# A change to a kernel

A Trainium2 kernel in Tile for eight cores. Each change is traced through the code before it is run; then its result is given, and at the end why.

## The inputs

From the reference program:

~~~python
D_MODEL = 1024
BATCH = 1
SEQ = 256
DEPTH = 1
MIX_WIDTH = D_MODEL
MOBA_WIDTH = MIX_WIDTH // 2
MOBA_HEAD_DIM = 64
MOBA_HEADS = MOBA_WIDTH // MOBA_HEAD_DIM
MOBA_BLOCK = 256
MOBA_TOPK = 3
QUERY_CHUNK = 128
GDN_WIDTH = MIX_WIDTH - MOBA_WIDTH
GDN_HEAD_DIM = 128
GDN_HEADS = GDN_WIDTH // GDN_HEAD_DIM
GDN_CONV = 4
GDN_CHUNK = 64
IN_SPLITS = (MOBA_WIDTH,) * 4 + (GDN_WIDTH,) * 4 + (GDN_HEADS, GDN_HEADS)
IN_WIDTH = sum(IN_SPLITS)
RMS_EPS = 1e-6
NEG_INF = -1e30
kernel_name = "hymba_moba_gated_deltanet_sandwich"
_drawn_inputs = setup_float32
def setup_float32(seed: int = 0) -> dict:
    key = jax.random.key(0)
    ks = jax.random.split(key, 9)
    f32 = jnp.float32
    x = jax.random.normal(ks[0], (BATCH, SEQ, D_MODEL), f32)
    norm_pre_w = 1.0 + 0.05 * jax.random.normal(ks[1], (DEPTH, D_MODEL), f32)
    w_in = jax.random.normal(ks[2], (DEPTH, D_MODEL, IN_WIDTH), f32) * D_MODEL ** -0.5
    conv_w = jax.random.normal(ks[3], (DEPTH, GDN_CONV, 3 * GDN_WIDTH), f32) * GDN_CONV ** -0.5
    a_log = jnp.log(jax.random.uniform(ks[4], (DEPTH, GDN_HEADS), f32, minval=1.0, maxval=16.0))
    dt = jnp.exp(jax.random.uniform(ks[5], (DEPTH, GDN_HEADS), f32,
                                    minval=math.log(1e-3), maxval=math.log(1e-1)))
    dt_bias = dt + jnp.log(-jnp.expm1(-dt))
    gdn_norm_w = 1.0 + 0.05 * jax.random.normal(ks[6], (DEPTH, GDN_HEAD_DIM), f32)
    w_out = jax.random.normal(ks[7], (DEPTH, MIX_WIDTH, D_MODEL), f32) * MIX_WIDTH ** -0.5
    norm_post_w = 1.0 + 0.05 * jax.random.normal(ks[8], (DEPTH, D_MODEL), f32)
    return {"x": x, "norm_pre_w": norm_pre_w, "w_in": w_in, "conv_w": conv_w,
            "a_log": a_log, "dt_bias": dt_bias, "gdn_norm_w": gdn_norm_w,
            "w_out": w_out, "norm_post_w": norm_post_w}
def setup_float32(seed=0):
    import zlib
    import numpy as np
    out = dict(_drawn_inputs(seed))
    spreads = {}
    factors = {}
    for name, (base, spread) in spreads.items():
        noise = np.random.default_rng([zlib.crc32(name.encode()), seed]).standard_normal(out[name].shape)
        drawn = base * np.exp(spread * noise) if base else spread * noise
        out[name] = __import__('jax').numpy.asarray(drawn.astype(out[name].dtype))
    for name, factor in factors.items():
        out[name] = (out[name] * factor).astype(out[name].dtype)
    return out
def setup_inputs():
    return {k: jnp.asarray(v).astype(jnp.bfloat16) for k, v in setup_float32(0).items()}
~~~

## The kernel

This version passes the check below.

~~~python
import ml_dtypes
from concourse import mybir
import concourse.bass as bass
from concourse.libnrt import get_dma_mask_from_physical, logical_to_physical_core_id
from concourse.replica_groups import CoreAddress
F32 = mybir.dt.float32
BF = mybir.dt.bfloat16
FP = mybir.dt.float16
ACT = mybir.ActivationFunctionType
ALU = mybir.AluOpType
AX = mybir.AxisListType
E = mybir.EngineType
SC = 0.125
EPS = 1e-6
EPSK = EPS * SC * SC
def input_shard_spec():
    return {}
def route(arm, r):
    lg = arm.logical - arm.logical % 8 + r
    ph = logical_to_physical_core_id(lg, arm.node_id_4)
    peer = CoreAddress.from_physical(ph)
    mask = get_dma_mask_from_physical(logical_to_physical_core_id(arm.logical, arm.node_id_4), ph)
    bits = [i for i in range(16) if mask >> i & 1][:8]
    assert len(bits) == 8
    return peer.pnc, peer.rid, sum(1 << i for i in bits)
def kernel(tc, ins, outs):
    nc = tc.nc
    V, S, G, T = nc.vector, nc.scalar, nc.gpsimd, nc.tensor
    x = ins["x"][0]
    w_in = ins["w_in"][0].rearrange("(p k) n -> p k n", k=8)
    w_out = ins["w_out"][0]
    out = outs[0][0]
    with tc.sbuf_pool(name="sb", bufs=1) as sb, tc.psum_pool(name="ps", bufs=8) as ps, tc.manual_schedule(engines={E.Activation, E.PE, E.DVE, E.Pool, E.SP}):
        cnt = [0]
        def st(shape, dtype, name):
            cnt[0] += 1
            return sb.tile(shape, dtype, name=f"{name}_{cnt[0]}")
        def pt(shape, dtype=F32):
            return ps.tile(shape, dtype, name="ps", tag="ps")
        S.preload_act_table_set("natural_log_exp_and_others")
        xt = [st([128, 1024], BF, "x") for _ in range(2)]
        wpre = st([128, 8], BF, "wpre")
        for b in range(2):
            nc.sync.dma_start(out=xt[b][:], in_=x[b * 128:(b + 1) * 128])
            if b == 0:
                nc.sync.dma_start(out=wpre[:], in_=ins["norm_pre_w"][0].rearrange("(p k) -> p k", k=8))
        cw = st([48, 128], BF, "cw")
        nc.sync.dma_start(out=cw[:], in_=ins["conv_w"][0].rearrange("t (s c) -> (t s) c", c=128))
        wab = st([128, 8, 8], BF, "wab")
        nc.sync.dma_start(out=wab[:], in_=w_in[:, :, 4096:4104])
        C = {}
        idf = C["idf"] = st([128, 128], F32, "idf")
        zb = C["zb"] = st([128, 512], BF, "zb")
        V.memset(zb[:], 0.0)
        G.memset(idf[:], 0.0)
        G.affine_select(out=idf[:], in_=idf[:], pattern=[[-1, 128]], compare_op=ALU.not_equal, fill=1.0, base=0, channel_multiplier=1)
        actA = st([128, 8, 32], BF, "actA")
        actB = st([128, 8, 32], BF, "actB")
        fin = st([128, 8, 256], BF, "fin")
        ob = st([128, 256], BF, "ob")
        XR = {"q": st([128, 256], FP, "xq"), "z": st([128, 256], BF, "xz")}
        with tc.collective(replica_groups=[list(range(8))], shared_outs=[actA[:], actB[:], fin[:], XR["q"][:], XR["z"][:]], sems=8) as cc:
            rA, rB, rX, rZ, *rF = cc.sems
            ad = st([128, 2, 4], BF, "ad")
            nc.gpsimd.dma_start(out=ad[:, 0], in_=ins["a_log"].broadcast_to([128, 4]))
            nc.gpsimd.dma_start(out=ad[:, 1], in_=ins["dt_bias"].broadcast_to([128, 4]))
            gnw = C["gnw"] = st([128, 1], BF, "gnw")
            nc.gpsimd.dma_start(out=gnw[:], in_=ins["gdn_norm_w"].rearrange("o p -> p o"))
            gnw32 = C["gnw32"] = st([128, 1], F32, "gnw32")
            onef = C["onef"] = st([128, 128], F32, "onef")
            V.memset(onef[:], 1.0)
            idb = C["idb"] = st([128, 128], BF, "idb")
            V.tensor_copy(out=idb[:], in_=idf[:])
            eps = C["eps"] = st([128, 1], F32, "eps")
            V.memset(eps[:], EPS)
            hlf = C["hlf"] = st([128, 2], F32, "hlf")
            V.memset(hlf[:], -0.5)
            onh = C["onh"] = st([128, 1], FP, "onh")
            V.memset(onh[:], 1.0)
            KAP = 128.0 * 128.0 * EPS
            khi = float(ml_dtypes.bfloat16(KAP))
            rn = C["rn"] = st([128, 2, 128], BF, "rn")
            V.memset(rn[:, 0], khi)
            V.memset(rn[:, 1], KAP - khi)
            oneb = C["oneb"] = st([128, 128], BF, "oneb")
            V.memset(oneb[:], 1.0)
            e5 = C["e5"] = st([128, 1], F32, "e5")
            V.memset(e5[:], 128.0 * EPS * EPSK)
            r32 = st([128, 32], F32, "r32")
            V.tensor_reduce(out=r32[:], in_=idf[:].rearrange("p (j t) -> p t j", j=4), axis=AX.X, op=ALU.add)
            m4 = st([128, 4, 32], F32, "m4")
            V.tensor_copy(out=m4[:], in_=r32[:].unsqueeze(1).to_broadcast([128, 4, 32]))
            sl8 = st([128, 8], F32, "sl8")
            for h in range(8):
                V.memset(sl8[:, h:h + 1], 8.0 * 2.0 ** -(h + 1))
            pw = pt([128, 512])
            for i in range(5):
                T.matmul(out=pw[:], lhsT=zb[:, 0:128], rhs=zb[:], start=True, stop=True)
            pxt = [pt([128, 4, 128], BF) for _ in range(4)]
            pc = pt([128, 48], BF)
            for b in range(2):
                for k in range(8):
                    T.transpose(out=pxt[2 * b + k // 4][:, k % 4], in_=xt[b][:].rearrange("t (p k) -> t k p", k=8)[:, k], identity=idb[:])
            T.transpose(out=pc[:], in_=cw[:], identity=idb[0:48, 0:48])
            pid = nc.partition_id()
            pid = nc.s_assert_within(nc.snap(pid), 0, 7)
            hd = nc.s_assert_within(nc.snap(pid & 3), 0, 3)
            off1 = nc.s_assert_within(nc.snap(2048 + pid * 128), 2048, 2944)
            off2 = nc.s_assert_within(nc.snap(512 + pid * 128 + (pid >> 2) * 2048), 512, 3456)
            W = {nm: st([128, 8, 128], BF, "w" + nm) for nm in "12gqvz"}
            nc.scalar.dma_start(out=W["1"][:], in_=w_in[:, :, bass.ds(off1, 128)])
            nc.sync.dma_start(out=W["2"][:], in_=w_in[:, :, bass.ds(off2, 128)])
            io = st([128, 256], F32, "io")
            G.iota(io[:], pattern=[[1, 256]], base=0, channel_multiplier=0, allow_small_or_imprecise_dtypes=True)
            wout = st([128, 8, 1024], BF, "wout")
            xr = st([128, 256], BF, "xr")
            wpost = st([128, 256], BF, "wpost")
            def load_wout(i):
                nc.sync.dma_start(out=wout[:, 2 * i:2 * i + 2], in_=w_out[256 * i:256 * (i + 1)].rearrange("(c p) n -> p c n", p=128))
            def load_rest():
                nc.sync.dma_start(out=xr[:], in_=x[bass.ds(pid * 32, 32)].rearrange("t (j f) -> j t f", j=4))
                nc.sync.dma_start(out=wpost[:], in_=ins["norm_post_w"][0].rearrange("(j f) -> j f", j=4).unsqueeze(1).to_broadcast([4, 32, 256]))
            sl = st([128, 2], F32, "sl")
            V.tensor_copy(out=sl[:], in_=sl8[:].rearrange("p (h j) -> p h j", j=2)[:, bass.ds(hd, 1)].rearrange("p o j -> p (o j)"))
            bias = C["bias"] = st([128, 2, 2, 256], BF, "bias")
            C["io"], C["sl"] = io, sl
            PN = {nm: st([128, 260], FP, "pn" + nm) for nm in "12gqvz"}
            for nm in "12":
                V.memset(PN[nm][:, 0:4], 0.0)
            idh = C["idh"] = st([128, 128], FP, "idh")
            V.tensor_copy(out=idh[:], in_=idf[:])
            nidh = C["nidh"] = st([128, 128], FP, "nidh")
            V.tensor_scalar(out=nidh[:], in0=idf[:], scalar1=-1.0, scalar2=None, op0=ALU.mult)
            xT = st([128, 8, 256], BF, "xT")
            ss = st([128, 2], F32, "ss")
            scr = st([128, 1024], BF, "scr")
            for b in range(2):
                S.activation(out=scr[:], in_=xt[b][:], func=ACT.Square, accum_out=ss[:, b:b + 1])
            cwT = C["cwT"] = st([128, 2, 4], F32, "cwT")
            for b in range(2):
                for h in range(2):
                    V.tensor_tensor(out=xT[:, 4 * h:4 * h + 4, b * 128:(b + 1) * 128], in0=pxt[2 * b + h][:], in1=wpre[:, 4 * h:4 * h + 4].unsqueeze(2).to_broadcast([128, 4, 128]), op=ALU.mult)
            for i, o in ((0, pid), (1, hd + 8)):
                V.tensor_scalar(out=cwT[:, i], in0=pc[:].rearrange("p (t a) -> p t a", a=12)[:, :, bass.ds(o, 1)].rearrange("p t o -> p (t o)"), scalar1=SC, scalar2=None, op0=ALU.mult)
            rstd = st([128, 2], F32, "rstd")
            rsh = st([128, 2, 2], BF, "rsh")
            lr = st([128, 2], F32, "lr")
            S.activation(out=lr[:], in_=ss[:], func=ACT.Ln, scale=1.0 / 1024, bias=eps[:])
            S.activation(out=rsh[:, 0], in_=lr[:], func=ACT.Exp, scale=-0.5)
            S.activation(out=rstd[:], in_=lr[:], func=ACT.Exp, scale=-0.5)
            G.tensor_tensor(out=rsh[:, 1], in0=rstd[:], in1=rsh[:, 0], op=ALU.subtract)
            u1 = C["u1"] = st([128, 4, 128], BF, "u1")
            G.memset(u1[:], 1.0)
            G.affine_select(out=u1[:, 0:2], in_=u1[:, 0:2], pattern=[[0, 2], [1, 128]], compare_op=ALU.is_ge, fill=0.0, base=0, channel_multiplier=-1)
            mU = C["mU"] = st([128, 128], BF, "mU")
            G.affine_select(out=mU[:], in_=zb[:, 0:128], pattern=[[1, 128]], compare_op=ALU.is_gt, fill=-1e30, base=0, channel_multiplier=-1)
            bc = st([128, 256], F32, "bc")
            dgs = C["dgs"] = st([128, 2, 4, 128], BF, "dgs")
            pr = {}
            def make_bc():
                pb = pt([128, 256])
                for w in range(2):
                    for b in range(2):
                        T.matmul(out=pb[:, b * 128:b * 128 + 128], lhsT=rsh[:, w, b:b + 1].to_broadcast([128, 128]), rhs=idb[:], start=(w == 0 and b == 0), stop=(w == 1 and b == 1))
                S.copy(out=bc[:], in_=pb[:])
            def diag_conv(eng, si):
                for t in range(4):
                    eng.tensor_scalar(out=dgs[:, si, t], in0=idb[:], scalar1=cwT[:, si, t:t + 1], scalar2=None, op0=ALU.mult)
            def proj(nm, ks=range(8), ts=slice(0, 256)):
                if nm not in pr:
                    pr[nm] = pt([128, 256])
                for k in ks:
                    T.matmul(out=pr[nm][:, ts], lhsT=W[nm][:, k], rhs=xT[:, k, ts], start=(k == 0), stop=(k == 7))
            def norm(nm):
                V.tensor_tensor(out=PN[nm][:, 4:260], in0=pr[nm][:], in1=bc[:], op=ALU.mult)
            def keep_warm(n=512):
                p = pt([128, 512])
                T.matmul(out=p[:, 0:n], lhsT=zb[:, 0:128], rhs=zb[:, 0:n], start=True, stop=True)
            C["keep_warm"] = keep_warm
            def gates_mm(p):
                for b in range(2):
                    for k in range(8):
                        T.matmul(out=p[:, b], lhsT=xT[:, k, b * 128:(b + 1) * 128], rhs=wab[:, k], start=(k == 0), stop=(k == 7))
            cv = C["cv"] = {}
            def conv(nm, si):
                p = cv[nm] = pt([128, 256])
                for t in range(4):
                    T.matmul(out=p[:], lhsT=dgs[:, si, t], rhs=PN[nm][:, 1 + t:257 + t], start=(t == 0), stop=(t == 3))
            def sigmoid(out, in_, scale):
                S.activation(out=out, in_=in_, func=ACT.Exp, scale=-scale)
                S.activation(out=out, in_=out, func=ACT.Ln, bias=1.0)
                S.activation(out=out, in_=out, func=ACT.Exp, scale=-1.0)
            actT = st([128, 256], BF, "actT")
            a2a = "R p (S t) -> S p R t"
            pid4 = pid < 4
            pms = []
            def out_proj(act, first):
                if first:
                    pms.append(pt([128, 256]))
                pm = pms[-1]
                for c in (range(0, 4) if first else range(4, 8)):
                    for j in range(4):
                        T.matmul(out=pm[32 * j:32 * j + 32], lhsT=act[:, c], rhs=wout[:, c, 256 * j:256 * j + 256], start=(c == 0), stop=(c == 7))
            def tail():
                cc.wait_inc(rB, 16, acquire=[actB[:]])
                out_proj(actB, False)
                pm = pms[-1]
                s2 = st([128, 1], F32, "s2")
                scr2 = st([128, 256], BF, "scr2")
                S.activation(out=scr2[:], in_=pm[:], func=ACT.Square, accum_out=s2[:])
                t1 = st([128, 256], F32, "t1")
                V.tensor_tensor(out=t1[:], in0=pm[:], in1=wpost[:], op=ALU.mult)
                p2 = pt([128, 1])
                T.matmul(out=p2[:], lhsT=m4[:].rearrange("p j t -> p (j t)"), rhs=s2[:], start=True, stop=True)
                r_ = st([128, 1], F32, "r_")
                S.activation(out=r_[:], in_=p2[:], func=ACT.Ln, scale=1.0 / 1024, bias=eps[:])
                S.activation(out=r_[:], in_=r_[:], func=ACT.Exp, scale=-0.5)
                parts = [(slice(32 * j, 32 * j + 32), rF[j]) for j in range(4)]
                V.scalar_tensor_tensor(out=ob[:], in0=t1[:], scalar=r_[:], in1=xr[:], op0=ALU.mult, op1=ALU.add)
                for hp, rr in parts:
                    inc = cc.remote_dma_broadcast_einops(fin[hp], ob[hp], remote_sem=rr, repeat="R p f -> S p R f")
                for hp, rr in parts:
                    cc.wait_inc(rr, inc, acquire=[fin[hp]])
                for j in range(4):
                    nc.sync.dma_start(out=out.rearrange("(r t) f -> t r f", r=8)[:, :, 256 * j:256 * j + 256], in_=fin[32 * j:32 * j + 32])
            def send_a(src):
                assert cc.remote_dma_broadcast_einops(actA[:], src, remote_sem=rA, rearrange=a2a) == 16
            def send_b(src):
                assert cc.remote_dma_broadcast_einops(actB[:], src, remote_sem=rB, rearrange=a2a) == 16
            def wait_a():
                cc.wait_inc(rA, 16, acquire=[actA[:]])
            def send_partner(xs, zs):
                for arm in tc.SwitchCoreId([E.Pool], n=128):
                    pnc, rid, mask = route(arm, (arm.logical % 8 + 4) % 8)
                    for dst, src, sem in ((XR["q"], xs, rX), (XR["z"], zs, rZ)):
                        cc.remote_dma(dst[:], src[:], remote_sem=sem, pid=pnc, routing_id=rid, dma_engine_mask=mask)
            def wait_partner():
                for nm, sem in (("q", rX), ("z", rZ)):
                    cc.wait_inc(sem, 8, acquire=[XR[nm][:]])
            C.update(send_a=send_a, send_b=send_b, wait_a=wait_a, send_partner=send_partner, wait_partner=wait_partner, out_proj=out_proj, wout=wout, actA=actA, load_wout=load_wout, load_rest=load_rest, w_in=w_in, W=W, hd=hd, pid=pid, XR=XR, nc=nc)
            with tc.If(pid4) as cmp:
                attention(nc, st, pt, C, proj, norm, make_bc, sigmoid, conv, diag_conv, PN, actT)
                tail()
            with cmp.Else():
                pr.clear()
                gdn(nc, st, pt, C, proj, norm, make_bc, sigmoid, conv, gates_mm, diag_conv, PN, actT, rstd, ad, hd)
                tail()
def attention(nc, st, pt, C, proj, norm, make_bc, sigmoid, conv, diag_conv, PN, actT):
    V, S, G, T = nc.vector, nc.scalar, nc.gpsimd, nc.tensor
    idb, idh, bias = C["idb"], C["idh"], C["bias"]
    W, w_in = C["W"], C["w_in"]
    for nm, off in (("q", 0), ("g", 3584), ("v", 1024), ("z", 1536)):
        nc.sync.dma_start(out=W[nm][:], in_=w_in[:, :, bass.ds(C["hd"] * 128 + off, 128)])
    C["load_rest"]()
    blk = [slice(0, 128), slice(128, 256)]
    units = [(h, b) for b in range(2) for h in range(2)]
    proj("1", ts=blk[0])
    make_bc()
    proj("1", ts=blk[1])
    diag_conv(V, 0)
    norm("1")
    for h, b in units:
        n = 128 * (b + 1)
        V.tensor_scalar(out=bias[:, h, b, 0:n], in0=C["io"][:, 0:n], scalar1=C["sl"][:, h:h + 1], scalar2=None, op0=ALU.mult)
        G.affine_select(out=bias[:, h, b, 0:n], in_=bias[:, h, b, 0:n], pattern=[[-1, n]], compare_op=ALU.is_ge, fill=-1e30, base=128 * b, channel_multiplier=1)
    V.tensor_copy(out=C["gnw32"][:], in_=C["gnw"][:])
    conv("1", 0)
    proj("2")
    norm("2")
    sq = st([128, 256], F32, "sq")
    xs = st([128, 256], FP, "xs")
    sigmoid(sq[:], C["cv"]["1"][:], 1.0 / SC)
    V.tensor_tensor(out=xs[:], in0=C["cv"]["1"][:], in1=sq[:], op=ALU.mult)
    ss = []
    for h, b in units:
        n = 128 * (b + 1)
        p = pt([128, 256])
        T.matmul(out=p[:, 0:n], lhsT=idb[:], rhs=bias[:, h, b, 0:n], start=True, stop=False)
        ss.append(p)
    proj("q")
    norm("q")
    V.memset(C["wout"][0:1, 0, 0:1], 0.0)
    for i in range(2):
        C["load_wout"](i)
    for i, (h, b) in enumerate(units):
        hp = slice(64 * h, 64 * h + 64)
        n = 128 * (b + 1)
        T.matmul(out=ss[i][:, 0:n], lhsT=PN["q"][hp, 4 + 128 * b:132 + 128 * b], rhs=PN["2"][hp, 4:4 + n], start=False, stop=True)
    proj("g")
    mx = st([128, 4], F32, "mx")
    nm = st([128, 4], F32, "nm")
    sm = st([128, 4], F32, "sm")
    rs = st([128, 4], F32, "rs")
    dg = st([128, 4, 128], BF, "dg")
    Pm = [st([128, 256], BF, "Pm") for _ in range(4)]
    def rowmax(i):
        V.tensor_reduce(out=mx[:, i:i + 1], in_=ss[i][:, 0:128 * (units[i][1] + 1)], axis=AX.X, op=ALU.max)
    def expo(i):
        n = 128 * (units[i][1] + 1)
        V.tensor_scalar(out=nm[:, i:i + 1], in0=mx[:, i:i + 1], scalar1=-0.125, scalar2=None, op0=ALU.mult)
        S.activation(out=Pm[i][:, 0:n], in_=ss[i][:, 0:n], func=ACT.Exp, scale=0.125, bias=nm[:, i:i + 1], accum_out=sm[:, i:i + 1])
    rowmax(0)
    rowmax(1)
    expo(0)
    rowmax(2)
    expo(1)
    rowmax(3)
    expo(2)
    norm("g")
    expo(3)
    thz = st([128, 256], F32, "thz")
    zs = st([128, 256], BF, "zs")
    sigmoid(thz[:], PN["g"][:, 4:260], 1.0)
    proj("v")
    for i in range(4):
        V.reciprocal(out=rs[:, i:i + 1], in_=sm[:, i:i + 1])
        if i == 1:
            norm("v")
        if i % 2:
            for j in (i - 1, i):
                V.tensor_scalar(out=dg[:, j], in0=idb[:], scalar1=rs[:, j:j + 1], scalar2=None, op0=ALU.mult)
    vn = st([128, 2, 128], FP, "vn")
    pv = pt([128, 2, 128], FP)
    proj("z")
    PT = [st([128, 2, 128], BF, "PT") for _ in range(4)]
    sz = st([128, 256], BF, "sz")
    tz = st([128, 256], F32, "tz")
    V.scalar_tensor_tensor(out=zs[:], in0=thz[:], scalar=C["gnw32"][:], in1=PN["g"][:, 4:260], op0=ALU.mult, op1=ALU.mult)
    V.memset(C["wout"][0:1, 4, 0:1], 0.0)
    for i in (2, 3):
        C["load_wout"](i)
    norm("z")
    C["send_partner"](xs, zs)
    C["send_b"](C["zb"][:, 0:256])
    for i, (h, b) in enumerate(units):
        pT = pt([128, 2, 128])
        for s in range(b + 1):
            T.matmul(out=pT[:, s], lhsT=Pm[i][:, 128 * s:128 * s + 128], rhs=dg[:, i], start=True, stop=True)
        if i == 1:
            for s in range(2):
                T.transpose(out=pv[:, s], in_=PN["v"][:, 4 + s * 128:4 + (s + 1) * 128], identity=idh[:])
            S.activation(out=tz[:], in_=PN["z"][:, 4:260], func=ACT.Exp, scale=-1.0)
        S.copy(out=PT[i][:, 0:b + 1], in_=pT[:, 0:b + 1])
    for _ in range(5):
        C["keep_warm"]()
    S.activation(out=tz[:], in_=tz[:], func=ACT.Ln, bias=1.0)
    S.copy(out=vn[:], in_=pv[:])
    S.activation(out=tz[:], in_=tz[:], func=ACT.Exp, scale=-1.0)
    V.tensor_tensor(out=sz[:], in0=tz[:], in1=PN["z"][:, 4:260], op=ALU.mult)
    for b in range(2):
        o = pt([128, 128])
        for h in range(2):
            hp = slice(64 * h, 64 * h + 64)
            for s in range(b + 1):
                T.matmul(out=o[hp, :], lhsT=vn[:, s, hp], rhs=PT[2 * b + h][:, s], start=(s == 0), stop=(s == b))
        V.tensor_tensor(out=actT[:, 128 * b:128 * b + 128], in0=o[:], in1=sz[:, 128 * b:128 * b + 128], op=ALU.mult)
    C["send_a"](actT[:])
    for _ in range(6):
        C["keep_warm"]()
    C["wait_a"]()
    C["out_proj"](C["actA"], True)
    for _ in range(2):
        C["keep_warm"](256)
def gdn(nc, st, pt, C, proj, norm, make_bc, sigmoid, conv, gates_mm, diag_conv, PN, actT, rstd, ad, hd):
    V, S, G, T = nc.vector, nc.scalar, nc.gpsimd, nc.tensor
    idb, idh, nidh, u1, hlf, onh, zb, rn, oneb, e5 = (C[k] for k in ("idb", "idh", "nidh", "u1", "hlf", "onh", "zb", "rn", "oneb", "e5"))
    keep_warm, cv, XR = C["keep_warm"], C["cv"], C["XR"]
    blk = [slice(0, 128), slice(128, 256)]
    for i in range(4):
        C["load_wout"](i)
    C["load_rest"]()
    nea = st([128, 4], F32, "nea")
    S.activation(out=nea[:], in_=ad[:, 0], func=ACT.Exp)
    proj("1", ts=blk[0])
    make_bc()
    proj("1", ts=blk[1])
    pa = pt([128, 2, 8])
    gates_mm(pa)
    dgs, cwT = C["dgs"], C["cwT"]
    dth = st([128, 1], F32, "dth")
    V.tensor_copy(out=dth[:], in_=ad[:, 1, bass.ds(hd, 1)])
    nnea = st([128, 1], F32, "nnea")
    V.tensor_scalar(out=nnea[:], in0=nea[:, bass.ds(hd, 1)], scalar1=-1.0, scalar2=None, op0=ALU.mult)
    def diag(eng, si, t):
        eng.tensor_scalar(out=dgs[:, si, t], in0=idb[:], scalar1=cwT[:, si, t:t + 1], scalar2=None, op0=ALU.mult)
    for t in range(3):
        diag(V, 0, t)
    norm("1")
    y4 = st([128, 2, 2], F32, "y4")
    V.tensor_tensor(out=y4[:], in0=pa[:].rearrange("p b (a h) -> p a b h", a=2)[:, :, :, bass.ds(hd, 1)].rearrange("p a b o -> p a (b o)"), in1=rstd[:].unsqueeze(1).to_broadcast([128, 2, 2]), op=ALU.mult)
    diag(V, 0, 3)
    diag_conv(G, 1)
    C["send_a"](zb[:, 0:256])
    ay = st([128, 2], F32, "ay")
    beta = st([128, 2], F32, "beta")
    S.activation(out=ay[:], in_=y4[:, 1], func=ACT.Abs, bias=dth[:])
    S.activation(out=beta[:], in_=y4[:, 0], func=ACT.Exp, scale=-1.0)
    S.activation(out=ay[:], in_=ay[:], func=ACT.Exp, scale=-1.0)
    conv("1", 0)
    sk = st([128, 256], F32, "sk")
    S.activation(out=sk[:, blk[0]], in_=cv["1"][:, blk[0]], func=ACT.Exp, scale=-1.0 / SC)
    S.activation(out=ay[:], in_=ay[:], func=ACT.Ln, bias=1.0)
    S.activation(out=sk[:, blk[1]], in_=cv["1"][:, blk[1]], func=ACT.Exp, scale=-1.0 / SC)
    for kw in (dict(func=ACT.Ln, bias=1.0), dict(func=ACT.Exp, scale=-1.0)):
        for b in range(2):
            S.activation(out=sk[:, blk[b]], in_=sk[:, blk[b]], **kw)
    y = st([128, 2], F32, "y")
    V.tensor_scalar(out=y[:], in0=y4[:, 1], scalar1=dth[:], scalar2=0.0, op0=ALU.add, op1=ALU.max)
    V.tensor_scalar(out=y[:], in0=y[:], scalar1=nnea[:], scalar2=None, op0=ALU.mult)
    g = st([128, 2], F32, "g")
    gs = st([128, 2, 2], BF, "gs")
    V.tensor_scalar(out=beta[:], in0=beta[:], scalar1=1.0, scalar2=None, op0=ALU.add)
    V.scalar_tensor_tensor(out=g[:], in0=ay[:], scalar=nnea[:], in1=y[:], op0=ALU.mult, op1=ALU.add)
    V.scalar_tensor_tensor(out=gs[:, 0], in0=ay[:], scalar=nnea[:], in1=y[:], op0=ALU.mult, op1=ALU.add)
    V.reciprocal(out=beta[:], in_=beta[:])
    V.tensor_tensor(out=gs[:, 1], in0=g[:], in1=gs[:, 0], op=ALU.subtract)
    proj("2")
    norm("2")
    pg = pt([128, 2])
    pb = [pt([128, 128]) for _ in range(2)]
    kx = pt([128, 2, 128])
    for b in range(2):
        T.matmul(out=pb[b][:], lhsT=idb[:], rhs=C["mU"][:], start=True, stop=False)
    def gbc(out, w, b, cols, start, stop):
        T.matmul(out=out, lhsT=gs[:, w, b:b + 1].to_broadcast([128, 128]), rhs=u1[:, cols], start=start, stop=stop)
    for w in range(2):
        T.matmul(out=pg[:], lhsT=u1[:, 0], rhs=gs[:, w], start=(w == 0), stop=False)
        T.matmul(out=pg[:, 1:2], lhsT=u1[:, 2], rhs=gs[:, w, 0:1], start=False, stop=(w == 1))
        gbc(pb[0][:], w, 0, 0, False, w == 1)
        gbc(pb[1][:], w, 0, 2, False, False)
        gbc(pb[1][:], w, 1, 0, False, w == 1)
    nGc = st([128, 2], F32, "nGc")
    V.tensor_scalar(out=nGc[:], in0=pg[:], scalar1=-1.0, scalar2=None, op0=ALU.mult)
    DS = st([128, 3, 128], F32, "DS")
    for b in range(2):
        S.activation(out=DS[:, 2 * b], in_=pb[b][:], func=ACT.Exp, bias=nGc[:, b:b + 1])
    K = st([128, 256], FP, "Xk")
    k2 = st([128, 256], FP, "k2")
    for b in range(2):
        V.tensor_tensor(out=K[:, blk[b]], in0=cv["1"][:, blk[b]], in1=sk[:, blk[b]], op=ALU.mult)
    for b in range(2):
        V.tensor_tensor(out=k2[:, blk[b]], in0=K[:, blk[b]], in1=K[:, blk[b]], op=ALU.mult)
    kk = [pt([128, 128]) for _ in range(2)]
    for b in range(2):
        T.matmul(out=kk[b][:], lhsT=K[:, blk[b]], rhs=K[:, blk[b]], start=True, stop=True)
    cv["2"] = pt([128, 256])
    def conv_v(ts):
        for t in ts:
            T.matmul(out=cv["2"][:], lhsT=dgs[:, 1, t], rhs=PN["2"][:, 1 + t:257 + t], start=(t == 0), stop=(t == 3))
    conv_v((0, 1))
    psk = pt([128, 2])
    for b in range(2):
        T.matmul(out=psk[:, b:b + 1], lhsT=k2[:, blk[b]], rhs=onh[:], start=True, stop=True)
    T.matmul(out=kx[:, 0], lhsT=K[:, blk[0]], rhs=K[:, blk[1]], start=True, stop=True)
    Qm = [st([128, 128], FP, "Qm") for _ in range(2)]
    Pm = [st([128, 128], FP, "Pm") for _ in range(2)]
    sse = st([128, 2], F32, "sse")
    rc = st([128, 2], F32, "rc")
    c = st([128, 2], F32, "c")
    V.tensor_tensor(out=Qm[0][:], in0=kk[0][:], in1=DS[:, 0], op=ALU.mult)
    V.tensor_tensor(out=Qm[1][:], in0=kk[1][:], in1=DS[:, 2], op=ALU.mult)
    V.tensor_scalar(out=sse[:], in0=psk[:], scalar1=EPSK, scalar2=None, op0=ALU.add)
    V.reciprocal(out=rc[:], in_=sse[:])
    ptq = [pt([128, 128], FP) for _ in range(2)]
    for b in range(2):
        T.transpose(out=ptq[b][:], in_=Qm[b][:], identity=idh[:])
    conv_v((2, 3))
    for w in range(2):
        gbc(kx[:, 1], w, 0, 2, w == 0, False)
        gbc(kx[:, 1], w, 1, 0, False, w == 1)
    for b in range(2):
        V.tensor_scalar(out=Pm[b][:], in0=ptq[b][:], scalar1=rc[:, b:b + 1], scalar2=beta[:, b:b + 1], op0=ALU.mult, op1=ALU.mult)
    V.tensor_tensor(out=c[:], in0=beta[:], in1=rc[:], op=ALU.mult)
    nc1 = st([128, 1], F32, "nc1")
    V.tensor_scalar(out=nc1[:], in0=c[:, 1:2], scalar1=-1.0, scalar2=None, op0=ALU.mult)
    sv = st([128, 256], F32, "sv")
    S.activation(out=sv[:], in_=cv["2"][:], func=ACT.Exp, scale=-1.0 / SC)
    S.activation(out=sv[:], in_=sv[:], func=ACT.Ln, bias=1.0)
    XT = [st([128, 128], FP, "XT") for _ in range(2)]
    for b in range(2):
        G.tensor_copy(out=XT[b][:], in_=idh[:])
    Qx = st([128, 128], FP, "Qx")
    rho = st([128, 2], F32, "rho")
    G.tensor_tensor(out=rho[:], in0=sse[:], in1=hlf[:], op=ALU.pow)
    br = st([128, 2], F32, "br")
    G.tensor_tensor(out=br[:], in0=rho[:], in1=beta[:], op=ALU.mult)
    G.tensor_scalar(out=br[:], in0=br[:], scalar1=1.0 / SC, scalar2=None, op0=ALU.mult)
    for b in range(2):
        G.tensor_tensor(out=DS[:, 2 * b], in0=DS[:, 2 * b], in1=C["idf"][:], op=ALU.add)
    r = st([128, 2, 128], FP, "r")
    SQ = st([128, 3, 128], FP, "SQ")
    q2 = st([128, 256], BF, "q2")
    Q, sz = XR["q"], XR["z"]
    Xv = st([128, 256], FP, "Xv")
    nN = st([128, 128], FP, "nN")
    def update_x(it, P, dve=False):
        n = 128 - (1 << it)
        for b in range(2):
            px = pt([128, 128])
            T.matmul(out=px[0:n], lhsT=idh[:, 0:n], rhs=XT[b][:] if it else idh[:], start=True, stop=False)
            T.matmul(out=px[0:n], lhsT=P[b][:, 0:n], rhs=XT[b][:] if it else nidh[:], start=False, stop=True)
            if b and dve:
                V.tensor_copy(out=XT[b][0:n], in_=px[0:n])
            else:
                S.copy(out=XT[b][0:n], in_=px[0:n])
    Po = None
    for it in range(6):
        n = 128 - (1 << it)
        m = 128 - (2 << it)
        Pn = [st([128, 128], FP, "Pm") for _ in range(2)]
        Qn = [st([128, 128], FP, "Qm") for _ in range(2)]
        for b in range(2):
            if it < 5 or b == 1:
                pp = pt([128, 128])
                T.matmul(out=pp[:, 0:m], lhsT=Qm[b][0:n, :], rhs=Pm[b][0:n, 0:m], start=True, stop=True)
                V.tensor_scalar(out=Pn[b][:, 0:m], in0=pp[:, 0:m], scalar1=c[:, b:b + 1], scalar2=None, op0=ALU.mult)
            if it < 5 or b == 0:
                pq = pt([128, 128])
                lo = 0 if it < 5 else 64
                T.matmul(out=pq[0:m, lo:], lhsT=Pm[b][0:n, 0:m], rhs=Qm[b][0:n, lo:], start=True, stop=True)
                S.copy(out=Qn[b][0:m, lo:], in_=pq[0:m, lo:])
        if it == 0:
            S.activation(out=sv[:], in_=sv[:], func=ACT.Exp, scale=-1.0)
        if it == 2:
            S.activation(out=DS[:, 1], in_=kx[:, 1], func=ACT.Exp, bias=nGc[:, 0:1])
        if it:
            update_x(it - 1, Po, it == 2)
        if it == 1:
            V.tensor_tensor(out=Xv[:], in0=cv["2"][:], in1=sv[:], op=ALU.mult)
        if it == 2:
            pv = pt([128, 2, 128], FP)
            for b in range(2):
                T.transpose(out=pv[:, b], in_=Xv[:, blk[b]], identity=idh[:])
        if it == 3:
            V.tensor_tensor(out=r[:], in0=pv[:], in1=br[:].unsqueeze(2).to_broadcast([128, 2, 128]), op=ALU.mult)
            C["wait_partner"]()
            sq = pt([128, 3, 128])
            T.matmul(out=sq[:, 0:2].rearrange("p a t -> p (a t)"), lhsT=K[:, blk[0]], rhs=Q[:], start=True, stop=True)
            T.matmul(out=sq[:, 2], lhsT=K[:, blk[1]], rhs=Q[:, blk[1]], start=True, stop=True)
            G.tensor_tensor(out=q2[:], in0=Q[:], in1=Q[:], op=ALU.mult)
        if it == 4:
            V.tensor_tensor(out=Qx[:], in0=kx[:, 0], in1=DS[:, 1], op=ALU.mult)
        Po, Pm, Qm = Pm, Pn, Qn
    pr0 = pt([128, 128])
    T.matmul(out=pr0[64:128], lhsT=Qm[0][0:64, 64:128], rhs=r[0:64, 0], start=True, stop=True)
    pn = pt([128, 128], FP)
    T.transpose(out=pn[:], in_=Qx[:], identity=idh[:])
    update_x(5, Po)
    S.activation(out=nN[:], in_=pn[:], func=ACT.Copy, scale=nc1[:])
    V.scalar_tensor_tensor(out=r[64:128, 0], in0=pr0[64:128], scalar=c[64:128, 0:1], in1=r[64:128, 0], op0=ALU.mult, op1=ALU.add)
    pz = pt([128, 128])
    T.matmul(out=pz[:], lhsT=XT[1][:], rhs=r[:, 1], start=True, stop=False)
    pz0 = pt([128, 128])
    T.matmul(out=pz0[:], lhsT=XT[0][:], rhs=r[:, 0], start=True, stop=True)
    pe = pt([128, 128])
    T.matmul(out=pe[:], lhsT=nN[:], rhs=XT[1][:], start=True, stop=True)
    z0 = st([128, 128], FP, "z0")
    z1 = st([128, 128], FP, "z1")
    Et = st([128, 128], FP, "Et")
    V.tensor_tensor(out=SQ[:, 2], in0=sq[:, 2], in1=DS[:, 2], op=ALU.mult)
    V.tensor_copy(out=z0[:], in_=pz0[:])
    S.copy(out=Et[:], in_=pe[:])
    ps1 = pt([128, 128])
    T.matmul(out=ps1[0:64], lhsT=Pm[1][:, 0:64], rhs=SQ[:, 2], start=True, stop=True)
    for i in (0, 1):
        V.tensor_tensor(out=SQ[:, i], in0=sq[:, i], in1=DS[:, i], op=ALU.mult)
    V.tensor_tensor(out=SQ[0:64, 2], in0=ps1[0:64], in1=SQ[0:64, 2], op=ALU.add)
    o2 = [st([128, 128], BF, "o2") for _ in range(2)]
    tt = [st([128, 128], F32, "tt") for _ in range(2)]
    rb = [st([128, 128], F32, "rb") for _ in range(2)]
    po = [pt([128, 128]) for _ in range(2)]
    prr = [pt([128, 128]) for _ in range(2)]
    for b in range(2):
        for w in range(2):
            T.matmul(out=prr[b][:], lhsT=rn[:, w], rhs=q2[:, blk[b]], start=(w == 0), stop=False)
    T.matmul(out=pz[:], lhsT=Et[:], rhs=z0[:], start=False, stop=True)
    T.matmul(out=po[0][:], lhsT=z0[:], rhs=SQ[:, 0], start=True, stop=True)
    T.matmul(out=po[1][:], lhsT=z0[:], rhs=SQ[:, 1], start=True, stop=False)
    V.tensor_copy(out=z1[:], in_=pz[:])
    S.activation(out=o2[0][:], in_=po[0][:], func=ACT.Square)
    keep_warm(256)
    T.matmul(out=po[1][:], lhsT=z1[:], rhs=SQ[:, 2], start=False, stop=True)
    T.matmul(out=prr[0][:], lhsT=oneb[:], rhs=o2[0][:], start=False, stop=True)
    V.tensor_tensor(out=tt[0][:], in0=po[0][:], in1=sz[:, blk[0]], op=ALU.mult)
    S.activation(out=o2[1][:], in_=po[1][:], func=ACT.Square)
    S.activation(out=rb[0][:], in_=prr[0][:], func=ACT.Ln, scale=1.0 / 128, bias=e5[:])
    T.matmul(out=prr[1][:], lhsT=oneb[:], rhs=o2[1][:], start=False, stop=True)
    V.tensor_tensor(out=tt[1][:], in0=po[1][:], in1=sz[:, blk[1]], op=ALU.mult)
    S.activation(out=rb[1][:], in_=prr[1][:], func=ACT.Ln, scale=1.0 / 128, bias=e5[:])
    for b in range(2):
        S.activation(out=rb[b][:], in_=rb[b][:], func=ACT.Exp, scale=-0.5)
        V.tensor_tensor(out=actT[:, blk[b]], in0=tt[b][:], in1=rb[b][:], op=ALU.mult)
    C["send_b"](actT[:])
    C["wait_a"]()
    C["out_proj"](C["actA"], True)
    for _ in range(2):
        keep_warm(512)
~~~

## The check

Each version is built for the chip and then run in the instruction-level simulator with its race detector on. The run must end, and the outputs must be finite and agree with the reference within bounds. A version can fail by a data race, a semaphore race, a deadlock, NaN or inf, wrong values, a read of memory that it has not written, or a refusal by the build. The simulator fills memory that was never written with NaN and refuses most reads of bytes that still belong to an earlier tile. Tile gives a tile its slot at its first write; tiles of one tag take their slots in the order in which the code first writes them, while other ready work may be reordered; a deadlock over slots is found when the kernel is built.

## Change 1, to the kernel above

~~~diff
--- before.py
+++ after.py
@@ -237,7 +237,7 @@
             def wait_partner():
                 for nm, sem in (("q", rX), ("z", rZ)):
                     cc.wait_inc(sem, 8, acquire=[XR[nm][:]])
-            C.update(send_a=send_a, send_b=send_b, wait_a=wait_a, send_partner=send_partner, wait_partner=wait_partner, out_proj=out_proj, wout=wout, actA=actA, load_wout=load_wout, load_rest=load_rest, w_in=w_in, W=W, hd=hd, pid=pid, XR=XR, nc=nc)
+            C.update(send_a=send_a, send_b=send_b, wait_a=wait_a, send_partner=send_partner, wait_partner=wait_partner, out_proj=out_proj, wout=wout, actA=actA, load_wout=load_wout, load_rest=load_rest, w_in=w_in, W=W, hd=hd, pid=pid, XR=XR, nc=nc, pr=pr, bc=bc)
             with tc.If(pid4) as cmp:
                 attention(nc, st, pt, C, proj, norm, make_bc, sigmoid, conv, diag_conv, PN, actT)
                 tail()
@@ -264,6 +264,7 @@
         V.tensor_scalar(out=bias[:, h, b, 0:n], in0=C["io"][:, 0:n], scalar1=C["sl"][:, h:h + 1], scalar2=None, op0=ALU.mult)
         G.affine_select(out=bias[:, h, b, 0:n], in_=bias[:, h, b, 0:n], pattern=[[-1, n]], compare_op=ALU.is_ge, fill=-1e30, base=128 * b, channel_multiplier=1)
     V.tensor_copy(out=C["gnw32"][:], in_=C["gnw"][:])
+    C["send_b"](C["zb"][:, 0:256])
     conv("1", 0)
     proj("2")
     norm("2")
@@ -331,7 +332,6 @@
         C["load_wout"](i)
     norm("z")
     C["send_partner"](xs, zs)
-    C["send_b"](C["zb"][:, 0:256])
     for i, (h, b) in enumerate(units):
         pT = pt([128, 2, 128])
         for s in range(b + 1):
@@ -378,59 +378,66 @@
     gates_mm(pa)
     dgs, cwT = C["dgs"], C["cwT"]
     dth = st([128, 1], F32, "dth")
-    V.tensor_copy(out=dth[:], in_=ad[:, 1, bass.ds(hd, 1)])
     nnea = st([128, 1], F32, "nnea")
-    V.tensor_scalar(out=nnea[:], in0=nea[:, bass.ds(hd, 1)], scalar1=-1.0, scalar2=None, op0=ALU.mult)
     def diag(eng, si, t):
         eng.tensor_scalar(out=dgs[:, si, t], in0=idb[:], scalar1=cwT[:, si, t:t + 1], scalar2=None, op0=ALU.mult)
-    for t in range(3):
+    for t in range(2):
         diag(V, 0, t)
+    V.tensor_copy(out=dth[:], in_=ad[:, 1, bass.ds(hd, 1)])
+    V.tensor_scalar(out=nnea[:], in0=nea[:, bass.ds(hd, 1)], scalar1=-1.0, scalar2=None, op0=ALU.mult)
+    for t in (2, 3):
+        S.activation(out=dgs[:, 0, t], in_=idb[:], func=ACT.Copy, scale=cwT[:, 0, t:t + 1])
     norm("1")
     y4 = st([128, 2, 2], F32, "y4")
     V.tensor_tensor(out=y4[:], in0=pa[:].rearrange("p b (a h) -> p a b h", a=2)[:, :, :, bass.ds(hd, 1)].rearrange("p a b o -> p a (b o)"), in1=rstd[:].unsqueeze(1).to_broadcast([128, 2, 2]), op=ALU.mult)
-    diag(V, 0, 3)
-    diag_conv(G, 1)
+    for t in range(3):
+        diag(G, 1, t)
     C["send_a"](zb[:, 0:256])
     ay = st([128, 2], F32, "ay")
     beta = st([128, 2], F32, "beta")
     S.activation(out=ay[:], in_=y4[:, 1], func=ACT.Abs, bias=dth[:])
-    S.activation(out=beta[:], in_=y4[:, 0], func=ACT.Exp, scale=-1.0)
     S.activation(out=ay[:], in_=ay[:], func=ACT.Exp, scale=-1.0)
+    S.activation(out=ay[:], in_=ay[:], func=ACT.Ln, bias=1.0)
     conv("1", 0)
     sk = st([128, 256], F32, "sk")
     S.activation(out=sk[:, blk[0]], in_=cv["1"][:, blk[0]], func=ACT.Exp, scale=-1.0 / SC)
-    S.activation(out=ay[:], in_=ay[:], func=ACT.Ln, bias=1.0)
+    S.activation(out=beta[:], in_=y4[:, 0], func=ACT.Exp, scale=-1.0)
     S.activation(out=sk[:, blk[1]], in_=cv["1"][:, blk[1]], func=ACT.Exp, scale=-1.0 / SC)
     for kw in (dict(func=ACT.Ln, bias=1.0), dict(func=ACT.Exp, scale=-1.0)):
         for b in range(2):
             S.activation(out=sk[:, blk[b]], in_=sk[:, blk[b]], **kw)
     y = st([128, 2], F32, "y")
     V.tensor_scalar(out=y[:], in0=y4[:, 1], scalar1=dth[:], scalar2=0.0, op0=ALU.add, op1=ALU.max)
+    diag(V, 1, 3)
     V.tensor_scalar(out=y[:], in0=y[:], scalar1=nnea[:], scalar2=None, op0=ALU.mult)
     g = st([128, 2], F32, "g")
     gs = st([128, 2, 2], BF, "gs")
-    V.tensor_scalar(out=beta[:], in0=beta[:], scalar1=1.0, scalar2=None, op0=ALU.add)
     V.scalar_tensor_tensor(out=g[:], in0=ay[:], scalar=nnea[:], in1=y[:], op0=ALU.mult, op1=ALU.add)
     V.scalar_tensor_tensor(out=gs[:, 0], in0=ay[:], scalar=nnea[:], in1=y[:], op0=ALU.mult, op1=ALU.add)
-    V.reciprocal(out=beta[:], in_=beta[:])
     V.tensor_tensor(out=gs[:, 1], in0=g[:], in1=gs[:, 0], op=ALU.subtract)
-    proj("2")
-    norm("2")
     pg = pt([128, 2])
     pb = [pt([128, 128]) for _ in range(2)]
     kx = pt([128, 2, 128])
-    for b in range(2):
-        T.matmul(out=pb[b][:], lhsT=idb[:], rhs=C["mU"][:], start=True, stop=False)
     def gbc(out, w, b, cols, start, stop):
         T.matmul(out=out, lhsT=gs[:, w, b:b + 1].to_broadcast([128, 128]), rhs=u1[:, cols], start=start, stop=stop)
+    proj("2", ts=blk[0])
+    V.tensor_tensor(out=PN["2"][:, 4:132], in0=C["pr"]["2"][:, blk[0]], in1=C["bc"][:, blk[0]], op=ALU.mult)
+    V.tensor_scalar(out=beta[:], in0=beta[:], scalar1=1.0, scalar2=None, op0=ALU.add)
+    for b in range(2):
+        T.matmul(out=pb[b][:], lhsT=idb[:], rhs=C["mU"][:], start=True, stop=False)
     for w in range(2):
         T.matmul(out=pg[:], lhsT=u1[:, 0], rhs=gs[:, w], start=(w == 0), stop=False)
         T.matmul(out=pg[:, 1:2], lhsT=u1[:, 2], rhs=gs[:, w, 0:1], start=False, stop=(w == 1))
+    proj("2", ts=blk[1])
+    for w in range(2):
         gbc(pb[0][:], w, 0, 0, False, w == 1)
+    for w in range(2):
         gbc(pb[1][:], w, 0, 2, False, False)
         gbc(pb[1][:], w, 1, 0, False, w == 1)
     nGc = st([128, 2], F32, "nGc")
     V.tensor_scalar(out=nGc[:], in0=pg[:], scalar1=-1.0, scalar2=None, op0=ALU.mult)
+    V.reciprocal(out=beta[:], in_=beta[:])
+    V.tensor_tensor(out=PN["2"][:, 132:260], in0=C["pr"]["2"][:, blk[1]], in1=C["bc"][:, blk[1]], op=ALU.mult)
     DS = st([128, 3, 128], F32, "DS")
     for b in range(2):
         S.activation(out=DS[:, 2 * b], in_=pb[b][:], func=ACT.Exp, bias=nGc[:, b:b + 1])
@@ -438,20 +445,17 @@
     k2 = st([128, 256], FP, "k2")
     for b in range(2):
         V.tensor_tensor(out=K[:, blk[b]], in0=cv["1"][:, blk[b]], in1=sk[:, blk[b]], op=ALU.mult)
-    for b in range(2):
-        V.tensor_tensor(out=k2[:, blk[b]], in0=K[:, blk[b]], in1=K[:, blk[b]], op=ALU.mult)
+        G.tensor_tensor(out=k2[:, blk[b]], in0=K[:, blk[b]], in1=K[:, blk[b]], op=ALU.mult)
     kk = [pt([128, 128]) for _ in range(2)]
-    for b in range(2):
-        T.matmul(out=kk[b][:], lhsT=K[:, blk[b]], rhs=K[:, blk[b]], start=True, stop=True)
     cv["2"] = pt([128, 256])
     def conv_v(ts):
         for t in ts:
             T.matmul(out=cv["2"][:], lhsT=dgs[:, 1, t], rhs=PN["2"][:, 1 + t:257 + t], start=(t == 0), stop=(t == 3))
-    conv_v((0, 1))
+    T.matmul(out=kk[0][:], lhsT=K[:, blk[0]], rhs=K[:, blk[0]], start=True, stop=True)
+    conv_v((0,))
+    T.matmul(out=kk[1][:], lhsT=K[:, blk[1]], rhs=K[:, blk[1]], start=True, stop=True)
+    conv_v((1, 2, 3))
     psk = pt([128, 2])
-    for b in range(2):
-        T.matmul(out=psk[:, b:b + 1], lhsT=k2[:, blk[b]], rhs=onh[:], start=True, stop=True)
-    T.matmul(out=kx[:, 0], lhsT=K[:, blk[0]], rhs=K[:, blk[1]], start=True, stop=True)
     Qm = [st([128, 128], FP, "Qm") for _ in range(2)]
     Pm = [st([128, 128], FP, "Pm") for _ in range(2)]
     sse = st([128, 2], F32, "sse")
@@ -462,20 +466,24 @@
     V.tensor_scalar(out=sse[:], in0=psk[:], scalar1=EPSK, scalar2=None, op0=ALU.add)
     V.reciprocal(out=rc[:], in_=sse[:])
     ptq = [pt([128, 128], FP) for _ in range(2)]
-    for b in range(2):
-        T.transpose(out=ptq[b][:], in_=Qm[b][:], identity=idh[:])
-    conv_v((2, 3))
+    T.transpose(out=ptq[0][:], in_=Qm[0][:], identity=idh[:])
+    for b in range(2):
+        T.matmul(out=psk[:, b:b + 1], lhsT=k2[:, blk[b]], rhs=onh[:], start=True, stop=True)
+    T.transpose(out=ptq[1][:], in_=Qm[1][:], identity=idh[:])
+    T.matmul(out=kx[:, 0], lhsT=K[:, blk[0]], rhs=K[:, blk[1]], start=True, stop=True)
     for w in range(2):
         gbc(kx[:, 1], w, 0, 2, w == 0, False)
         gbc(kx[:, 1], w, 1, 0, False, w == 1)
     for b in range(2):
         V.tensor_scalar(out=Pm[b][:], in0=ptq[b][:], scalar1=rc[:, b:b + 1], scalar2=beta[:, b:b + 1], op0=ALU.mult, op1=ALU.mult)
     V.tensor_tensor(out=c[:], in0=beta[:], in1=rc[:], op=ALU.mult)
-    nc1 = st([128, 1], F32, "nc1")
-    V.tensor_scalar(out=nc1[:], in0=c[:, 1:2], scalar1=-1.0, scalar2=None, op0=ALU.mult)
     sv = st([128, 256], F32, "sv")
+    Xv = st([128, 256], FP, "Xv")
     S.activation(out=sv[:], in_=cv["2"][:], func=ACT.Exp, scale=-1.0 / SC)
     S.activation(out=sv[:], in_=sv[:], func=ACT.Ln, bias=1.0)
+    S.activation(out=sv[:], in_=sv[:], func=ACT.Exp, scale=-1.0)
+    S.activation(out=DS[:, 1], in_=kx[:, 1], func=ACT.Exp, bias=nGc[:, 0:1])
+    V.tensor_tensor(out=Xv[:, blk[0]], in0=cv["2"][:, blk[0]], in1=sv[:, blk[0]], op=ALU.mult)
     XT = [st([128, 128], FP, "XT") for _ in range(2)]
     for b in range(2):
         G.tensor_copy(out=XT[b][:], in_=idh[:])
@@ -485,13 +493,14 @@
     br = st([128, 2], F32, "br")
     G.tensor_tensor(out=br[:], in0=rho[:], in1=beta[:], op=ALU.mult)
     G.tensor_scalar(out=br[:], in0=br[:], scalar1=1.0 / SC, scalar2=None, op0=ALU.mult)
+    nc1 = st([128, 1], F32, "nc1")
+    G.tensor_scalar(out=nc1[:], in0=c[:, 1:2], scalar1=-1.0, scalar2=None, op0=ALU.mult)
     for b in range(2):
         G.tensor_tensor(out=DS[:, 2 * b], in0=DS[:, 2 * b], in1=C["idf"][:], op=ALU.add)
     r = st([128, 2, 128], FP, "r")
     SQ = st([128, 3, 128], FP, "SQ")
     q2 = st([128, 256], BF, "q2")
     Q, sz = XR["q"], XR["z"]
-    Xv = st([128, 256], FP, "Xv")
     nN = st([128, 128], FP, "nN")
     def update_x(it, P, dve=False):
         n = 128 - (1 << it)
@@ -519,41 +528,40 @@
                 lo = 0 if it < 5 else 64
                 T.matmul(out=pq[0:m, lo:], lhsT=Pm[b][0:n, 0:m], rhs=Qm[b][0:n, lo:], start=True, stop=True)
                 S.copy(out=Qn[b][0:m, lo:], in_=pq[0:m, lo:])
+        if it < 5:
+            update_x(it, Pm, it >= 3)
         if it == 0:
-            S.activation(out=sv[:], in_=sv[:], func=ACT.Exp, scale=-1.0)
-        if it == 2:
-            S.activation(out=DS[:, 1], in_=kx[:, 1], func=ACT.Exp, bias=nGc[:, 0:1])
-        if it:
-            update_x(it - 1, Po, it == 2)
+            V.tensor_tensor(out=Xv[:, blk[1]], in0=cv["2"][:, blk[1]], in1=sv[:, blk[1]], op=ALU.mult)
         if it == 1:
-            V.tensor_tensor(out=Xv[:], in0=cv["2"][:], in1=sv[:], op=ALU.mult)
-        if it == 2:
             pv = pt([128, 2, 128], FP)
             for b in range(2):
                 T.transpose(out=pv[:, b], in_=Xv[:, blk[b]], identity=idh[:])
+        if it in (1, 2):
+            b = it - 1
+            S.activation(out=r[:, b], in_=pv[:, b], func=ACT.Copy, scale=br[:, b:b + 1])
+        if it == 2:
+            V.tensor_tensor(out=Qx[:], in0=kx[:, 0], in1=DS[:, 1], op=ALU.mult)
+            pn = pt([128, 128], FP)
         if it == 3:
-            V.tensor_tensor(out=r[:], in0=pv[:], in1=br[:].unsqueeze(2).to_broadcast([128, 2, 128]), op=ALU.mult)
+            T.transpose(out=pn[:], in_=Qx[:], identity=idh[:])
             C["wait_partner"]()
-            sq = pt([128, 3, 128])
-            T.matmul(out=sq[:, 0:2].rearrange("p a t -> p (a t)"), lhsT=K[:, blk[0]], rhs=Q[:], start=True, stop=True)
-            T.matmul(out=sq[:, 2], lhsT=K[:, blk[1]], rhs=Q[:, blk[1]], start=True, stop=True)
+        if it == 4:
+            V.tensor_scalar(out=nN[:], in0=pn[:], scalar1=nc1[:], scalar2=None, op0=ALU.mult)
             G.tensor_tensor(out=q2[:], in0=Q[:], in1=Q[:], op=ALU.mult)
-        if it == 4:
-            V.tensor_tensor(out=Qx[:], in0=kx[:, 0], in1=DS[:, 1], op=ALU.mult)
         Po, Pm, Qm = Pm, Pn, Qn
     pr0 = pt([128, 128])
     T.matmul(out=pr0[64:128], lhsT=Qm[0][0:64, 64:128], rhs=r[0:64, 0], start=True, stop=True)
-    pn = pt([128, 128], FP)
-    T.transpose(out=pn[:], in_=Qx[:], identity=idh[:])
-    update_x(5, Po)
-    S.activation(out=nN[:], in_=pn[:], func=ACT.Copy, scale=nc1[:])
+    update_x(5, Po, True)
+    sq = pt([128, 3, 128])
+    T.matmul(out=sq[:, 2], lhsT=K[:, blk[1]], rhs=Q[:, blk[1]], start=True, stop=True)
     V.scalar_tensor_tensor(out=r[64:128, 0], in0=pr0[64:128], scalar=c[64:128, 0:1], in1=r[64:128, 0], op0=ALU.mult, op1=ALU.add)
-    pz = pt([128, 128])
-    T.matmul(out=pz[:], lhsT=XT[1][:], rhs=r[:, 1], start=True, stop=False)
     pz0 = pt([128, 128])
     T.matmul(out=pz0[:], lhsT=XT[0][:], rhs=r[:, 0], start=True, stop=True)
     pe = pt([128, 128])
     T.matmul(out=pe[:], lhsT=nN[:], rhs=XT[1][:], start=True, stop=True)
+    pz = pt([128, 128])
+    T.matmul(out=pz[:], lhsT=XT[1][:], rhs=r[:, 1], start=True, stop=False)
+    T.matmul(out=sq[:, 0:2].rearrange("p a t -> p (a t)"), lhsT=K[:, blk[0]], rhs=Q[:], start=True, stop=True)
     z0 = st([128, 128], FP, "z0")
     z1 = st([128, 128], FP, "z1")
     Et = st([128, 128], FP, "Et")
@@ -590,8 +598,9 @@
     for b in range(2):
         S.activation(out=rb[b][:], in_=rb[b][:], func=ACT.Exp, scale=-0.5)
         V.tensor_tensor(out=actT[:, blk[b]], in0=tt[b][:], in1=rb[b][:], op=ALU.mult)
+    for _ in range(2):
+        keep_warm(512)
     C["send_b"](actT[:])
     C["wait_a"]()
     C["out_proj"](C["actA"], True)
-    for _ in range(2):
-        keep_warm(512)
+    keep_warm(384)
~~~

### Trace

1. Hunks in order.
 - `C.update` gains `pr` and `bc`.
 - Attention: `send_b(zb)` moves from after `send_partner` to before `conv("1", 0)`. It touches `actB` and `rB`.
 - gdn head: `dth` and `nnea` move down. Taps 2 and 3 of `dgs[:, 0]` go to ScalarE, taps 0 to 2 of `dgs[:, 1]` to Pool, and tap 3 to VectorE. `beta` and `ay` are reordered.
 - `proj("2")` splits into two column halves, with the two normalising multiplies written out. The `pb` and `pg` matmuls move between the halves.
 - `k2` moves to Pool. The `kk` and `conv_v` matmuls interleave. The `psk` and `kx[:, 0]` matmuls leave their place.
 - They reappear among and after the `ptq` transposes. `nc1` moves to Pool. The last `sv` Exp, `DS[:, 1]` and half of `Xv` move before the loop.
 - Loop: `update_x(it, Pm, ...)` runs one trip earlier, and `pv`, `r`, `Qx`, `pn` and `nN` move. After it, `sq`, `pz`, `pz0` and `pe` are reordered.
 - End: two `keep_warm(512)` come before `send_b`, and one `keep_warm(384)` after `out_proj`.

2. New names. `pr` is one dictionary, cleared by `pr.clear()` in the Else branch before `gdn`. `C["pr"]` is the same object, so `C["pr"]["2"]` exists once `proj("2", ts=blk[0])` has run. `bc` is filled by `S.copy(out=bc[:], ...)` in `make_bc()`, which `gdn` calls early. Both names are good.

3. Could the early `send_b` in attention upset `rB`? Each core still sends to `actB` once: attention cores send `zb`, gdn cores send `actT`. The only wait is `cc.wait_inc(rB, 16, ...)` in `tail`, and the count of senders is unchanged. `zb` is written by `V.memset(zb[:], 0.0)` long before, and `actB` is first read after the wait. An earlier send overwrites nothing that is still needed.

4. The `dgs` writers. For set 0, taps 0 and 1 come from VectorE and taps 2 and 3 from `S.activation(... func=ACT.Copy, scale=cwT[:, 0, t:t + 1])`, a [128,1] SBUF pointer, which an ACTIVATE accepts. All four precede `conv("1", 0)`. For set 1, Pool writes taps 0, 1, 2 and `diag(V, 1, 3)` writes tap 3, all before `conv_v`. Operands are in SBUF, so Pool is legal there.

5. `ay` and `beta`. Abs, Exp and Ln on `ay` now run consecutively, before `g` reads it. `beta` gets Exp on ScalarE, then +1 on VectorE after the first half of `PN["2"]`, then the reciprocal, all before `Pm` and `c`. The order is whole.

6. `proj("2")` in halves. Each half is eight matmuls, with start at k=0 and stop at k=7. The second half's start clears the bank's bits, but not the data, and the first half is already complete. VectorE reads columns 0:128 while TensorE may write 128:256 of the same bank. Could they collide? Tile serialises two engines in one bank of one tensor, so they cannot. `PN["2"]` columns 4:132 and 132:260 are both written before `conv_v`, and 0:4 come from the memset.

7. The `psk` path. The changed order reads:
 `psk = pt([128, 2])`
 `V.tensor_tensor(out=Qm[0][:], ...)`, `V.tensor_tensor(out=Qm[1][:], ...)`
 `V.tensor_scalar(out=sse[:], in0=psk[:], scalar1=EPSK, ...)`
 `V.reciprocal(out=rc[:], in_=sse[:])`
 `T.transpose(out=ptq[0][:], ...)`
 `T.matmul(out=psk[:, b:b + 1], lhsT=k2[:, blk[b]], rhs=onh[:], ...)`.
 Does any other line write this `psk` before `sse`? The old pair of matmuls directly after `pt` is removed, and no other line names `psk`. So the code order has the read first and both writes afterwards.

8. Can a dependency turn that around? Tile derives read-after-write edges from the access history as the code is traced. At the `sse` line the history of `psk` is empty, so no edge makes VectorE wait for those matmuls. The later matmuls are writes after that read, which would point the other way. VectorE is also under `manual_schedule`, with `sse` ahead of `Pm`. The tile has no slot at that point either, because a slot comes only with the first write. So the access has no data of its own behind it: two columns never written under this name, in a bank that at best belonged to an earlier tile.

9. Consequence if execution carried on: `sse` feeds `rc`, then `Pm`, `c`, `rho` and `br`, so every gdn core's result depends on it. Wrong values or NaN would come after the read itself.

10. Slots, since a build-time deadlock would come earlier. First writes in gdn run: `pr["1"]`, the `make_bc` tile, `pa`, `cv["1"]`, `pr["2"]`, `pb[0]`, `pb[1]`, `pg`, `kk[0]`, `cv["2"]`, `kk[1]`, `ptq[0]`, `psk`, `ptq[1]`, `kx`. At `kk[0]`, `pr["1"]`, the `make_bc` tile and `pa` are already done with. `ptq[0]` comes after `Qm[0]`, hence after `K` has released `cv["1"]`. `psk`, `ptq[1]` and `kx` find slots freed by `PN["2"]`, the `DS` activations and `nGc`. `psk`'s own read lies before its slot, the anomaly of step 8.

11. The loop. At trip 0 the long-lived tiles are `cv["2"]` and `kx`. Two `pp`, two `pq` and two `px` make eight. `cv["2"]` is released by the second `Xv` half that trip. At trip 2, `kx` and `pv` are live and both released, then `pn` lives from its write at trip 3 to `nN` at trip 4. At trip 5 nothing is held over. No slot cycle appears.

12. `update_x(it, Pm, ...)` uses the trip's own `Pm` before `Po, Pm, Qm = Pm, Pn, Qn`. The old call at trip it used `Po` for it-1, the same matrix. `update_x(5, Po, True)` after the loop gets the trip-5 `Pm`. The factors agree. `pv` is written at trip 1, and `r[:, 0]` and `r[:, 1]` at trips 1 and 2, from transposes already issued.

13. `sq[:, 2]` and then `sq[:, 0:2]` have separate start and stop, with disjoint columns, and `sq[:, 2]` is complete before the second start. `pz` stays open until `Et` times `z0` in its own bank. `q2` and `Q` are read after `wait_partner` at trip 3. The final `keep_warm` calls take fresh tiles from zeros.

14. Weighing. The one fault is certain on every schedule: `sse` reads `psk` with no write before it. Being unallocated at that point, it could surface as a stall over the slot or a builder complaint, which the Trainium skill does not settle. The direct description is a read of memory never written, and the forecast is that the version fails by it.

Verdict before the run: it reads memory that it has not written, or goes out of bounds (chance of passing: 3 in 100).

### Result

The version read memory that it had not written, or went out of bounds.

~~~text
concourse.bass_interp.WorkerFailure: Worker process crashed during simulation: 5 (exit code 1), 6 (exit code 1), 7 (exit code 1), 8 (exit code 1)
Worker 5 raised RuntimeError: Attempt to read data for psum tensor ps_1059 (id: 53) accessed memory that's potentially conflicting with
- ps_1006 (line 39, id: 49)
(The other workers' errors are in this exception's `raised`, and on stderr.)
~~~

## Trying a fix

Steps 7 and 8 found it: the unwritten psum tensor read, ps_1059, is likely `psk`, and ps_1006 the earlier tile on its bytes. Workers 5 to 8 are likely the four gdn cores. Moving `sse` and `rc` below the `psk` matmuls keeps the new TensorE order.

~~~diff
--- before.py
+++ after.py
@@ -464,10 +464,10 @@
     V.tensor_tensor(out=Qm[0][:], in0=kk[0][:], in1=DS[:, 0], op=ALU.mult)
     V.tensor_tensor(out=Qm[1][:], in0=kk[1][:], in1=DS[:, 2], op=ALU.mult)
+    ptq = [pt([128, 128], FP) for _ in range(2)]
+    T.transpose(out=ptq[0][:], in_=Qm[0][:], identity=idh[:])
+    for b in range(2):
+        T.matmul(out=psk[:, b:b + 1], lhsT=k2[:, blk[b]], rhs=onh[:], start=True, stop=True)
     V.tensor_scalar(out=sse[:], in0=psk[:], scalar1=EPSK, scalar2=None, op0=ALU.add)
     V.reciprocal(out=rc[:], in_=sse[:])
-    ptq = [pt([128, 128], FP) for _ in range(2)]
-    T.transpose(out=ptq[0][:], in_=Qm[0][:], identity=idh[:])
-    for b in range(2):
-        T.matmul(out=psk[:, b:b + 1], lhsT=k2[:, blk[b]], rhs=onh[:], start=True, stop=True)
     T.transpose(out=ptq[1][:], in_=Qm[1][:], identity=idh[:])
     T.matmul(out=kx[:, 0], lhsT=K[:, blk[0]], rhs=K[:, blk[1]], start=True, stop=True)
~~~

Both columns of `psk` are now written before `sse` reads them, and `rc` still precedes `Pm`, `c` and `rho`. VectorE waits for TensorE, which waits for Pool's `k2` and for `Qm[0]`, both earlier, so no cycle arises. At the later first writes at most eight tiles are live, at trip 0. The remaining risk is a second fault in the many moved lines that this read hid; none was found in the slot counts or operands. Chance of passing: 88 in 100.

The patched version passed the check.

The run confirms that every check passes once `sse` follows both `psk` matmuls; the patched version was not run on a chip. The patch cures the fault and adds only the edge that the data needs. It gives up no part of the change: the TensorE and VectorE orders stay as changed. The matmuls could instead return to their old place before the `Qm` products, at the price of undoing that move.

## Why change 1 failed

The governing rule is that a read gets a read-after-write edge only to writes traced before it, and that most reads of bytes still belonging to an earlier tile are refused. The edge rule is stated in step 8; the refusal comes from the check and the message. Before the change, both `psk` matmuls stood above `sse`, which protected the read. A chip would be harmed too: the Trainium skill's PSUM page says data persists, so `sse` would be formed from leftovers (not run).

The trace in hindsight. Step 7 decided it, by listing `sse` above the only `psk` matmuls; step 8 explained why no edge repairs the order.

Two descriptions in step 1 are false. "taps 0 to 2 of `dgs[:, 1]` to Pool" is no move, since `diag_conv(G, 1)` already put all four taps there. "The `pb` and `pg` matmuls move between the halves" holds for `pg` and the `mU` matmuls, but the `gbc` matmuls into `pb` come after both halves. Neither touches the finding.

The result settles step 14's doubt: the program was built and the read itself was refused, with no stall. The patched version keeps the rest of change 1 and passes the check, which agrees with steps 10 to 13 in the simulator but tests none of them alone.

To carry over. When a change moves a tile's producing matmuls later in a Tile kernel, check that every read of that tile still stands after them in code order: a read traced before the first write gets no edge to it.
